# A change to a kernel

A Trainium2 kernel in Tile. Each change is traced through the code before it is run; then its result is given, and at the end why.

## The inputs

From the reference program:

~~~python
D_MODEL = 1024
BATCH = 1
SEQ = 4096
DEPTH = 1
DEC_BATCH = 8
DEC_SEQ = 8
PAST_LEN = 16384
PAGE_SIZE = 128
HEAD_DIM = 64
D_RWKV = D_MODEL // 2
D_ATTN = D_MODEL - D_RWKV
N_RWKV_HEADS = D_RWKV // HEAD_DIM
N_Q_HEADS = D_ATTN // HEAD_DIM
N_KV_HEADS = 2
Q_PER_KV = N_Q_HEADS // N_KV_HEADS
WINDOW = 128
D_DECAY_LORA = 64
D_AAA_LORA = 64
D_PLE = 256
D_SHIFT = 3 * D_RWKV + D_DECAY_LORA + D_AAA_LORA
D_KV = N_KV_HEADS * HEAD_DIM
D_IN = D_SHIFT + D_RWKV + D_ATTN + 2 * D_KV + D_ATTN
NORM_EPS = 1e-6
LNX_EPS = 64e-5
NEG_INF = -1e30
kernel_name = 'hymba_rwkv7_swa_sink_step'
_first_inputs = setup_inputs
_narrow_inputs = setup_inputs
~~~

The reference program's inputs, by name, type and shape:

~~~text
x_prompt: float32 [1, 4096, 1024]
x_sample: float32 [8, 8, 1024]
state_rwkv: float32 [1, 8, 8, 64, 64]
state_shift: float32 [1, 8, 1, 1664]
cache_k: float32 [1, 8, 128, 2, 64]
cache_v: float32 [1, 8, 128, 2, 64]
p_prompt: float32 [1, 1, 4096, 256]
p_sample: float32 [1, 8, 8, 256]
g_norm: float32 [1, 1024]
w_in: float32 [1, 1024, 3456]
mu_shift: float32 [1, 1664]
w0: float32 [1, 512]
w_dec2: float32 [1, 64, 512]
a0: float32 [1, 512]
w_a2: float32 [1, 64, 512]
k_k: float32 [1, 512]
k_a: float32 [1, 512]
r_k: float32 [1, 8, 64]
lnx_w: float32 [1, 512]
lnx_b: float32 [1, 512]
q_norm_w: float32 [1, 64]
k_norm_w: float32 [1, 64]
sinks: float32 [1, 8]
w_out: float32 [1, 1024, 1024]
g_ple: float32 [1, 1024]
w_ple_gate: float32 [1, 1024, 1024]
w_ple_proj: float32 [1, 256, 1024]
~~~

## The kernel

This version passes the check below. Parts that the changes do not touch are left out, as marked.

~~~python
import heapq
from contextlib import ExitStack
import numpy as np
import concourse.bass as bass
import concourse.tile as tile
from concourse import mybir
from concourse.masks import make_identity
from concourse._compat import with_exitstack
F32 = mybir.dt.float32
F32R = mybir.dt.float32r
F16 = mybir.dt.float16
BF16 = mybir.dt.bfloat16
I32 = mybir.dt.int32
U32 = mybir.dt.uint32
# ... lines 15 to 24 left out
GN = 2
AB = 5
SUP = 256
# ... lines 28 to 30 left out
EXP_M_HALF = 0.6065306597126334
RSQRT_MAGIC = 1597463007.0
V_MU = 0
V_W0 = 13
V_A0 = 17
V_KK = 21
V_KA = 25
V_RK = 29
V_GN = 33
V_GP = 41
# ... lines 41 to 54 stand in the diff
def shape_constants():
    r = np.arange(128)[:, None] % 64
    c = np.arange(64)[None, :]
    f = lambda m: np.broadcast_to(m, (128, m.shape[1])).astype(np.float32)
    cm = np.zeros((128, M_ALL), np.float32)
    def put(col, m):
        cm[:, col:col + m.shape[1]] = f(m)
# ... lines 62 to 70 stand in the diff
    for i, b in enumerate((1, 2, 4, 8, 16, 32)):
        put(M_LEV + 64 * i, f((r // (2 * b) == c // (2 * b)) & (r // b != c // b) & (c < r)) - eye)
    t = np.arange(SUP)[None, :]
    put(M_RST, f(t % CH != 0))
    put(M_RSTS, f(c % 8 != 0))
    put(M_IND, (np.arange(128)[:, None] // 64 == np.arange(2)[None, :]))
    put(M_BROW, f(r // 8 == np.arange(8)[None, :]))
    q = np.arange(128)[:, None]
    k = np.arange(128)[None, :]
    am = np.concatenate([k > q, k >= q, k > q % 8, np.arange(8)[None, :] <= q % 8], 1).astype(np.float32)
    return cm, am
class Pools:
    def __init__(self, by_tag, other):
        self.by_tag, self.other = by_tag, other
    def tile(self, shape, dt, tag, **kw):
        return self.by_tag.get(tag, self.other).tile(shape, dt, tag=tag, **kw)
# ... lines 87 to 107 left out
def hybrid_step(ctx: ExitStack, tc: tile.TileContext, I, O):
    nc = tc.nc
    T = I["x"].shape[0]
    NSUP = T // SUP
    NT = T // 128
    vec, act, pool, pe, sync = nc.vector, nc.scalar, nc.gpsimd, nc.tensor, nc.sync
    cst = ctx.enter_context(tc.tile_pool(name="cst", bufs=1))
    drp = ctx.enter_context(tc.tile_pool(name="drp", bufs=1, space=DRAM))
    def bc(ap, n):
        return ap.rearrange("p (a o) -> p a o", o=1).to_broadcast([ap.shape[0], ap.shape[1], n])
    def bcm(ap, n):
        return ap.rearrange("p (o a) -> p o a", o=1).to_broadcast([ap.shape[0], n, ap.shape[1]])
# ... lines 120 to 122 left out
    with tc.high_priority(offset=3000):
        sync.dma_start(vecs, I["vecs"])
    def vcol(c):
        return vecs[:, c:c + 1]
    wsl = ctx.enter_context(tc.tile_pool(name="wsl", bufs=1))
# ... lines 128 to 131 left out
    y_d = [drp.tile([SUP, 512], F32, name=f"y_d{j}") for j in range(NSUP)]
    y_d.append(drp.tile([NS, 512], F32, name="y_ds"))
    q_d = [drp.tile([128, NQ], F32, name=f"q_d{i}") for i in range(NT)]
    q_d.append(drp.tile([NS, NQ], F32, name="q_ds"))
    z_d = [drp.tile([128, DM], F32, name=f"z_d{i}") for i in range(NT)]
    z_d.append(drp.tile([NS, DM], F32, name="z_ds"))
    def together(calls, after=()):
        for i, (out, lhs, rhs) in enumerate(calls):
            ins = pe.matmul(out, lhs, rhs, start=True, stop=True)
            follow(ins, i, after)
    def alternate(a, b):
        return [x for pair in zip(a, b) for x in pair]
    def follow(ins, i, after=()):
# ... lines 145 to 150 left out
    def rsqrt_steps(tmp, x, y, scale, floor_, eps, who=""):
        p, n = x.shape[0], x.shape[1]
        xx = tmp.tile([128, 10], F32, tag="rs_x" + who, name="rs_x", bufs=2)[:p, :n]
        xh = tmp.tile([128, 10], F32, tag="rs_h" + who, name="rs_h", bufs=2)[:p, :n]
        t = tmp.tile([128, 10], F32, tag="rs_t" + who, name="rs_t", bufs=2)[:p, :n]
        a = tmp.tile([128, 10], F32, tag="rs_a" + who, name="rs_a", bufs=2)[:p, :n]
# ... lines 157 to 161 left out
        pool.tensor_scalar(xh, xx, -0.5, 0.0, ALU.mult, ALU.add)
        for it in range(3):
            pool.tensor_tensor(t, a, a, ALU.mult)
            pool.tensor_tensor(t, t, xh, ALU.mult)
            pool.tensor_scalar(t, t, 1.0, 1.5, ALU.mult, ALU.add)
            pool.tensor_tensor(y if it == 2 else a, t, a, ALU.mult)
    def rsqrt_column(tmp, x, y, scale, eps):
        p = x.shape[0]
# ... lines 170 to 176 left out
    def col_max(tmp, ps, mx, out):
        m = tmp.tile([128, 1], F32, tag="cm_m", name="cm_m", bufs=1)
        vec.tensor_reduce(m, mx, AX.X, ALU.max, apply_absolute_value=True)
        vec.tensor_scalar(m, m, 1e-30, None, ALU.max)
        ex = tmp.tile([128, 256], F32, tag="nex", name="cm_x", bufs=1)[:, 0:128]
# ... lines 182 to 184 left out
    def weight_scale(tmp, psum, mx, g, ng, col, post):
        if g is not None:
            m3 = mx.rearrange("p (g k) -> p g k", k=KT)
            vec.tensor_tensor(m3, m3, bcm(g, ng), ALU.mult)
        top = tmp.tile([128, 1], F32, tag="sw_t", name="sw_t", bufs=1)
# ... lines 190 to 192 left out
        gs = tmp.tile([128, KT], F32, tag="sw_g", name="sw_g", bufs=2)
# ... lines 194 to 200 left out
    def split(st, gs, hi, lo):
        act.activation(hi, st, AF.Copy, scale=gs)
        vec.scalar_tensor_tensor(lo, st, gs, hi, ALU.mult, ALU.subtract)
    def resident_weights(tmp, psum, W, src, groups, gcol, temp, cols, post):
        parts, S = {}, []
        for i, (a, b) in enumerate(groups):
# ... lines 207 to 210 left out
            def peak(k, d):
                if k == 0:
                    d["mx"] = tmp.tile([128, KT], F32, tag="sw_r", name="sw_r", bufs=4)
# ... lines 214 to 216 left out
            def convert(k, d, i=i, a=a, b=b):
                st, gs = d[k], d["gs"][:, k:k + 1]
                v = W[k][:, a:b].bitcast(F16)
# ... lines 220 to 226 left out
    def streamed_weights(tmp, psum, src, c0, groups, gcol, col, post, after=None):
# ... lines 228 to 237 left out
        def peak(k, g):
            if not d:
                d["mx"] = tmp.tile([128, 2 * KT], F32, tag="sw_m", name="sw_m", bufs=1)
# ... lines 241 to 249 left out
        def convert(k, g):
            a, b = groups[g]
            st = fetch(k, g)
            w = wsl.tile([128, 512], F32, tag="parts", name="parts", bufs=2).bitcast(F16)[:, 0:2 * (b - a)].rearrange(
# ... lines 254 to 256 left out
            if k % 2 == 0:
                wd[k // 2, g] = drp.tile([128, 2, 2, b - a], F16, name=f"wd{col}_{k}{g}")
# ... lines 259 to 263 left out
    def read_weights(wd, kk, g):
        n = wd[kk, g].shape[-1]
        w = ring().rearrange("p k n -> p (k n)").bitcast(F16)[:, 0:4 * n].rearrange("p (k i n) -> p k i n", k=2, i=2)
# ... lines 267 to 270 left out
    def embed_scales(tmp, psum):
        srcs = [(0, I["pT"], k, a, min(a + 512, T)) for k in range(2) for a in range(0, T, 512)]
        srcs += [(0, I["psT"], k, 0, NS) for k in range(2)]
        srcs += [(1, I["w_proj"], k, a, a + 512) for k in range(2) for a in (0, 512)]
        d, L = {}, []
        first = [min(i for i, x in enumerate(srcs) if x[0] == w) for w in range(2)] + [len(srcs)]
        def peak(i, w, src, k, a, b):
            if not d:
                d["mx"] = tmp.tile([128, 2 * KT + 8], F32, tag="sw_p", name="sw_p", bufs=1)
# ... lines 280 to 282 left out
        def scale():
            top = tmp.tile([128, 2], F32, tag="sw_q", name="sw_q", bufs=1)
# ... lines 285 to 290 left out
        for i, x in enumerate(srcs):
# ... lines 292 to 294 left out
    def phase1():
        with ExitStack() as es:
            sp = [es.enter_context(tc.tile_pool(name=f"p1{n}", bufs=2)) for n in "bcde"]
            ck = es.enter_context(tc.tile_pool(name="p1k", bufs=1))
            pg = es.enter_context(tc.tile_pool(name="p1g", bufs=1, space=PSUM))
            pw = es.enter_context(tc.tile_pool(name="p1w", bufs=1, space=PSUM))
            pm = es.enter_context(tc.tile_pool(name="p1m", bufs=2, space=PSUM))
            pi = es.enter_context(tc.tile_pool(name="p1i", bufs=2, space=PSUM))
            pc = es.enter_context(tc.tile_pool(name="p1h", bufs=1, space=PSUM))
            py = es.enter_context(tc.tile_pool(name="p1y", bufs=1, space=PSUM))
            cm = ck.tile([128, M_END], F32, name="cm")
            sync.dma_start(cm, I["masks"][:, 0:M_END])
# ... lines 307 to 326 stand in the diff
            vec.tensor_scalar(dv[:, 17:21], vecs[:, V_A0:V_A0 + 4], 0.5, None, ALU.mult)
            vec.tensor_scalar(dv[:, 21:25], vecs[:, V_KA:V_KA + 4], 0.5, None, ALU.mult)
# ... lines 329 to 341 stand in the diff
            sync.dma_start(lnb, I["lnx_b"])
            shin = ck.tile([128, NFB, 8], F32, name="shin")
            sync.dma_start(shin, I["shift"])
            carry = ck.tile([128, NFB], F32, name="carry")
            pool.memset(carry, 0.0)
# ... lines 347 to 353 stand in the diff
            for a in range(M_END, M_ALL, 512):
                b = min(a + 512, M_ALL)
# ... lines 356 to 361 stand in the diff
                if i > 1 and k < KT - 1:
                    return None
                if i == 0:
                    tag, bufs = ("AR", AB) if k < AB else ("UV", 3)
                else:
                    tag, bufs = ("TM", "LA")[k // 4] if i == 1 else "Ar", 4
                return sb.tile([128, 512], F32, tag=tag, name="wt", bufs=bufs)
            steps1, W1 = resident_weights(sb, mps, WS, I["w_in"], G1, V_GN, temp1, D1, 1.0 / XS)
            steps2, wdq = streamed_weights(sb, mps, I["w_in"], DSH, G2, V_GN, 2, 1.0 / XS)
            steps3, wdz = streamed_weights(sb, mps, I["w_in"], DSH + NQ, G3, V_GN, 4, 1.0 / XS)
            steps4, wdo = streamed_weights(sb, mps, I["w_out"], 0, G3, None, 6, 0.5, LAST)
            steps5, wdg = streamed_weights(sb, mps, I["w_gate"], 0, G3, V_GP, 8, 1.0 / XS, LAST)
# ... lines 374 to 380 left out
            def group_tile(u, key, shape, bufs):
                g = GD.setdefault(u // GN, {})
                if key not in g:
                    g[key] = sb.tile(shape, F32, tag=key, name=key, bufs=bufs)
# ... lines 385 to 391 left out
            NEXT = dict(zip(ORDER, ORDER[1:]))
            units = [(j, p) for j in range(NSUP + 1) for p in range(4)]
            UD = {}
            SD = {}
            def info(j):
                smp = j == NSUP
                return smp, (NS if smp else SUP), (1 if smp else 4)
            def x_tok(j, h):
                smp, n, nch = info(j)
                n = NS if smp else 128
                if j == ORDER[0]:
                    xt = sb.tile([128, 256], F32, tag="krv"[h % 3], name="xtok", bufs=3)[:n]
                else:
                    xt = sb.tile([128, 256], F32, tag="xtok", name="xtok", bufs=XT)[:n]
                r0 = 0 if smp else j * SUP + 128 * (h // 4)
                sync.dma_start(xt, I["xs" if smp else "x"][r0:r0 + n, 256 * (h % 4):256 * (h % 4) + 256])
                SD.setdefault(j, {})["x", h] = xt
            def x_feat(j, k):
                smp, n, nch = info(j)
                xf = sb.tile([128, 2, SUP], F32, tag="xf", name="xf", bufs=2)[:, :, :n]
                src = I["xsT"] if smp else I["xT"][:, j * SUP:(j + 1) * SUP]
                sync.dma_start(xf, src[128 * k:128 * k + 256].rearrange("(k p) t -> p k t", p=128))
                SD.setdefault(j, {})["xf", k] = xf
            def x_stats(j):
                L = []
                smp, n, nch = info(j)
                d = SD.setdefault(j, {})
                np_ = NS if smp else 128
                nh = 1 if smp else 2
                ss2 = sb.tile([128, 2, 4], F32, tag="ss2", name="ss2")[:np_, :nh]
                ss = sb.tile([128, 2], F32, tag="ss", name="ss")[:np_, :nh]
                def sq(h):
                    act.activation(d["x", h], d["x", h], AF.Square, accum_out=ss2[:, h // 4, h % 4:h % 4 + 1])
# ... lines 425 to 428 left out
                rs = sb.tile([128, 2], F32, tag="rs", name="rs")[:np_, :nh]
                def rstd():
                    vec.tensor_reduce(ss, ss2, AX.X, ALU.add)
                    rsqrt_steps(sb, ss, rs, 1.0 / DM, None, 1e-6)
                L.append((3.0, rstd))
                def spread():
                    ps = pg.tile([128, SUP], F32, tag="g", name="rb_ps")
                    for h in range(nh):
                        ex = sb.tile([128, 128], F32, tag="rex", name="rex", bufs=1)
                        vec.tensor_copy(ex[:np_], rs[:, h:h + 1].to_broadcast([np_, 128]))
                        pe.transpose(ps[:, h * 128:h * 128 + np_], ex[:np_], ident[:np_, :np_])
                    rb = sb.tile([128, SUP], F32, tag="rb", name="rb", bufs=1)[:, :n]
                    act.activation(rb, ps[:, :n], AF.Copy, scale=XS)
                    d["rb"] = rb
                L.append((1.0, spread))
                return L
            def x_split(j, k):
                smp, n, nch = info(j)
                d = SD[j]
                xf, rb = d["xf", k], d["rb"]
                t, bufs = ("s", 4) if smp else ("", XB)
                xh = sb.tile([128, 2, n], F16, tag="xh" + t, name="xh", bufs=bufs)
                xl = sb.tile([128, 2, n], F16, tag="xl" + t, name="xl", bufs=bufs)
                vec.tensor_tensor(xf, xf, bcm(rb, 2), ALU.mult)
                act.activation(xh, xf, AF.Copy)
                vec.tensor_tensor(xl, xf, xh, ALU.subtract)
                for i in range(2):
                    d["xh", k + i], d["xl", k + i] = xh[:, i], xl[:, i]
                if k + 4 < KT:
                    x_feat(j, k + 4)
            def gemm(j, blk, fin):
                smp, n, nch = info(j)
                st = {}
                def part(k):
                    if k == 0:
                        st["ps"] = pg.tile([128, SUP], F32, tag="g", name="g_ps")[:, :n]
                    xh, xl = SD[j]["xh", k], SD[j]["xl", k]
                    pos = 0 if blk == 12 else 3 * (blk % 4) + (2, 1, 3)[blk // 4]
                    grp = max(pos - 1, 0) // 3
                    wh, wl = W1[k, grp]
                    c = 128 * pos - G1[grp][0]
                    cs = slice(c, c + 128)
                    ps = st["ps"]
                    pe.matmul(ps, wh[:, cs], xh, start=k == 0, stop=False)
                    pe.matmul(ps, wh[:, cs], xl, start=False, stop=False)
                    LAST["g"] = pe.matmul(ps, wl[:, cs], xh, start=False, stop=k == KT - 1)
# ... lines 475 to 480 left out
            def shift(j, blk, ps, out):
                smp, n, nch = info(j)
# ... lines 483 to 485 left out
                act.activation(out, ps, AF.Copy, scale=om)
                if smp:
                    pv = ps.rearrange("p (b t) -> p b t", t=8)
                    ov = out.rearrange("p (b t) -> p b t", t=8)
                    vec.scalar_tensor_tensor(ov[:, :, 1:8], pv[:, :, 0:7], mud, ov[:, :, 1:8], ALU.mult, ALU.add)
                    vec.scalar_tensor_tensor(ov[:, :, 0], shin[:, blk, :], mu, ov[:, :, 0], ALU.mult, ALU.add)
                    act.activation(shin[:, blk, :], pv[:, :, 7], AF.Copy, scale=d1)
                else:
                    vec.scalar_tensor_tensor(out[:, 1:n], ps[:, 0:n - 1], mud, out[:, 1:n], ALU.mult, ALU.add)
                    vec.scalar_tensor_tensor(out[:, 0:1], carry[:, blk:blk + 1], mu, out[:, 0:1], ALU.mult, ALU.add)
                    act.activation(carry[:, blk:blk + 1], ps[:, n - 1:n], AF.Copy, scale=d1)
# ... lines 497 to 510 stand in the diff
                        shift(j, blk, ps, t)
# ... lines 512 to 525 stand in the diff
                    act.activation(ta, ps2, AF.Tanh, scale=0.5, bias=dcol(17 + p))
                    d["L"], d["ta"] = th, ta
                    pool.tensor_scalar(th, th, -0.5 * EXP_M_HALF, -0.5 * EXP_M_HALF, ALU.mult, ALU.add)
                L = gemm(j, 12, lora)
                for p in range(4):
                    L += gemm(j, 4 + p, fin(p, "k", 4 + p))
                    L.append((0.0, lambda p=p: dec(p)))
                    L += gemm(j, p, fin(p, "r", p))
                    last = gemm(j, 8 + p, fin(p, "v", 8 + p))
                    L += last
                return L
            def stage_w(j):
                halves = [(j, 0), (j, 1)] + ([(NSUP, 0)] if j == ORDER[0] else [])
                L = []
                def part(k, i, g, st):
                    jj, h = halves[i]
                    d, m = SD[jj], NS if jj == NSUP else 128
                    if k == 0:
                        st["ps"] = pw.tile([128, 512], F32, tag="w", name="w_ps")[:m, :st["n"]]
                    if i == 0 and k % 2 == 0:
                        st["w", k // 2] = read_weights(wdq if g < 2 else wdz, k // 2, g % 2)
                    xh, xl = d["xh", k][:, 128 * h:128 * h + m], d["xl", k][:, 128 * h:128 * h + m]
# ... lines 548 to 550 left out
                    for x, i in ((xh, 0), (xl, 0), (xh, 1)):
                        for a in range(0, st["n"], c):
                            pe.matmul(st["ps"][:, a:a + c], x, w[:, k % 2, i, a:a + c], start=k == 0 and x is xh and i == 0 and a == 0, stop=k == KT - 1 and i == 1 and a + c == st["n"])
                def fin(i, g, st):
# ... lines 555 to 557 left out
                    if g < 2:
                        act.activation(z, st["ps"], AF.Copy, scale=dsc[:m, 2:3])
                    else:
                        act.activation(z, st["ps"], AF.Tanh, scale=dsc[:m, 5:6])
                        vec.scalar_tensor_tensor(z, z, 1.0, st["ps"], ALU.add, ALU.mult)
                    act.dma_start((q_d if g < 2 else z_d)[i][:, a:b], z)
                for g, (a, b) in enumerate(G2 + G3):
                    st = {"n": b - a}
                    for i, (jj, h) in enumerate(halves):
# ... lines 567 to 576 left out
            def stage_c(u):
                j, p = units[u]
                smp, n, nch = info(j)
                d = UD[u]
                nb = 8 if smp else 4
                sg = n // nb
                hw = NS if smp else 128
                nh = 1 if smp else 2
# ... lines 585 to 587 left out
                def s1():
                    sq = sb.tile([128, SUP], F32, tag="fc", name="sq", bufs=2)[:, :n]
# ... lines 590 to 592 left out
                    vec.tensor_tensor_scan(lw, rsts if smp else rst, lw, 0.0, ALU.mult, ALU.add)
# ... lines 594 to 603 left out
                def s3():
# ... lines 605 to 613 left out
                    f = sb.tile([128, SUP], F32, tag="fc", name="fac", bufs=2)[:, :n]
# ... lines 615 to 618 left out
                def s3a():
                    d["k2"] = sb.tile([128, SUP], F32, tag="k2", name="k2", bufs=1)[:, :n]
                L.append((0.0, s3a))
                L.append((1.0, s3))
                def s4():
                    AR = sb.tile([128, 4, 2, CH], F32, tag="AR", name="AR", bufs=AB)
                    BK = sb.tile([128, 4, 2, CH], F32, tag="BK", name="BK", bufs=3)
                    d["AR"], d["BK"] = AR, BK
                    if smp:
# ... lines 628 to 634 left out
                    for q in range(2):
                        qs = slice(64 * q, 64 * q + 64)
                        d["w_ab"].append(pool.tensor_tensor(bk[1 - q][qs], c_seg(d["k2"])[qs], c_seg(d["L"])[qs], ALU.mult))
                    vec.scalar_tensor_tensor(d["r"], d["r"], vcol(V_RK + p), d["k2"], ALU.mult, ALU.mult)
                L.append((1.0, s4))
                def s5():
                    ex = sb.tile([128, 256], F32, tag="nex", name="nex", bufs=1).rearrange(
# ... lines 642 to 644 left out
                    ps = pm.tile([128, SUP], F32, tag="m", name="nb_ps")
# ... lines 646 to 650 left out
                def s6():
                    vec.tensor_tensor(d["ta"], d["ta"], d["k"], ALU.mult)
                    d["w_ab"].append(vec.tensor_tensor(d["art"], c_seg(d["k"]), d["P"][:, :, 0:sg], ALU.mult))
                    for q in range(2):
                        qs = slice(64 * q, 64 * q + 64)
                        d["w_ab"].append(vec.tensor_tensor(d["bk"][q][qs], c_seg(d["ta"])[qs], c_seg(d["L"])[qs], ALU.mult))
                L.append((1.0, s6))
                def s8():
# ... lines 659 to 661 left out
                    bo = group_tile(u, "bo", [128, GN, nch], 3)
                    for q in range(2):
                        os_ = slice(64 - 64 * q, 128 - 64 * q)
                        for h in range(min(nch, 2)):
                            act.activation(bo[os_, h::2], pb[64 * h:64 * h + 64, :nh, q], AF.Copy)
                    d["bo"] = bo
                L.append((1.0, s8))
                def s9():
# ... lines 670 to 674 left out
                    if smp:
                        d["s0"] = (UV.rearrange("p c q f -> p (c q f)")[:, 128:512].rearrange("p (b v) -> p b v", v=64),
                                   d["AR"][:, 1])
                        src = I["srwkv"][p].rearrange("p (b v) -> p b v", v=64)
                        sync.dma_start(d["s0"][0], src[:, 0:6])
                        sync.dma_start(d["s0"][1], src[:, 6:8])
                    for q in range(2):
                        os_ = slice(64 - 64 * q, 128 - 64 * q)
                        for r in range(min(nch, 2)):
                            act.activation(UV[os_, r:nch:2, q, :],
                                                      ps[64 * r:64 * r + 64, :nh, 64 * q:64 * q + 64], AF.Copy)
                L.append((1.0, s9))
                return L
            HALF = [slice(0, 64), slice(64, 128)]
            def stage_d(g):
                us = [g * GN + i for i in range(GN)]
                j = units[us[0]][0]
                smp, n, nch = info(j)
                ds = [UD[u] for u in us]
                d = GD[g]
                nb = GN * nch
                L = []
                def a0():
                    for e in ds:
                        e["LA"] = sb.tile([128, 2, 4, 64], F32, tag="LA", name="LA", bufs=4)
                        e["Ar"] = sb.tile([128, 2, 4, 64], F32, tag="Ar", name="Ar", bufs=4)
                    d["Nf"] = nf[1 if smp else 0]
                L.append((0.0, a0))
                def with_states(e):
                    ps = pi.tile([128, 8, 2, 8], F32, tag="i", name="x_ps")
                    AR = e["AR"]
                    for b in range(8):
                        sv = e["s0"][0][:, b] if b < 6 else e["s0"][1][:, b - 6]
                        for qs in HALF:
                            pe.matmul(ps[qs, b], sv[qs], AR[qs, 0, :, 8 * b:8 * b + 8], start=True, stop=True)
                    act.activation(AR[:, 2].rearrange("p i (b t) -> p b i t", t=8), ps, AF.Copy)
                if smp:
                    for e in ds:
                        L.append((0.5, lambda e=e: with_states(e)))
                def tmat(i):
                    e = ds[i]
                    pss = [pi.tile([128, 4, 128], F32, tag="i", name="t_ps") for q in range(2)]
# ... lines 717 to 729 stand in the diff
                            act.activation(e["LA"][qs, q], e["AR"][qs, :, 0, :], AF.Copy)
                for i in range(GN):
                    L.append((1.76, lambda i=i: tmat(i)))
                def m0():
                    Nf = d["Nf"][:, :nb]
                    M = d["M"] = mbd[:, :, :nb]
                    for q, hs in enumerate(HALF):
                        own = slice(64 * q, 64 * q + 64)
                        act.activation(M[hs, 0, :, own], Nf[hs], AF.Copy)
                        vec.tensor_tensor(M[hs, 1, :, own], Nf[hs], M[hs, 0, :, own], ALU.subtract)
                    DG = sb.tile([128, 2, GN * 4, 64], F16, tag="DG", name="DG", bufs=2)[:, :, :nb]
                    vec.tensor_tensor(DG[:, 1], Nf, bcm(mg1, nb), ALU.mult)
                    d["DG"] = DG
                L.append((1.2, m0))
                def tmt(e):
                    ps = pm.tile([128, 4, 128], F32, tag="m", name="bk_ps")
                    for c in range(nch):
                        pe.transpose(ps[:, c, :], e["BK"][:, c].rearrange("p a t -> p (a t)"), ident)
                    e["TM"] = sb.tile([128, 4, 2, 64], F32, tag="TM", name="TM", bufs=4)
                    act.activation(e["TM"][:, :nch].rearrange("p c q f -> p c (q f)"), ps[:, :nch], AF.Copy)
                for e in ds:
                    L.append((0.45, lambda e=e: tmt(e)))
                def mm(ps, lhs, rhs, fixed=False):
                    return [(ps[hs, m, :], lhs[hs, m, :], rhs[hs] if fixed else rhs[hs, m, :])
                            for m in range(nb) for hs in HALF]
                def mmd(ps, part, rhs):
                    together([(ps[:, m, :], d["M"][:, part, m], rhs(m)) for m in range(nb)])
                def mm2(ps, lhs1, lhs2, rhs, after):
                    i = 0
                    for m in range(nb):
                        for lhs, first in ((lhs1, True), (lhs2, False)):
                            for hs in HALF:
                                follow(pe.matmul(ps[hs, m, :], lhs[hs, m, :], rhs[hs, m, :], start=first, stop=not first),
# ... lines 763 to 766 left out
                def f16t(tag, bufs):
                    return sb.tile([128, GN * 4, 64], F16, tag=tag, name=tag, bufs=bufs)[:, :nb]
                def lev1():
                    ps = psn()
                    mmd(ps, 0, lambda m: eye16)
                    vec.tensor_tensor(d["DG"][:, 0], ps, bcm(msk[1], nb), ALU.mult)
                L.append((0.6, lev1))
                def levz(b):
# ... lines 775 to 777 left out
                    vec.tensor_tensor(Z, ps, bcm(msk[b], nb), ALU.mult)
                    d["Z"] = Z
                def levd(b):
                    DG, Z = d["DG"], d["Z"]
                    DN = sb.tile([128, 2, GN * 4, 64], F16, tag="DG", name="DG", bufs=2)[:, :, :nb]
                    p0, p1 = psn("dg_ps"), psn("dg_ps")
                    together(alternate(mm(p1, Z, DG[:, 1]), mm(p0, DG[:, 1], Z)))
                    act.activation(DN[:, 0], p0, AF.Copy)
                    act.activation(DN[:, 1], p1, AF.Copy)
                    d["DG"] = DN
                levels = (2, 4) if smp else (2, 4, 8, 16, 32)
# ... lines 789 to 792 left out
                def lastd():
# ... lines 794 to 796 left out
                    act.activation(d["D6"], ps, AF.Copy)
                L.append((0.6, lastd))
                def nz():
# ... lines 800 to 805 left out
                    vec.tensor_tensor(Zf, ps, bcm(mfin, nb), ALU.mult)
                    d["Zf"] = Zf
                L.append((1.2, nz))
                def lastg():
                    ps = psn()
                    together(mm(ps, d["D6"], eye16, fixed=True))
                    d["G6"], d["Zh"], d["Zl"] = f16t("G6", 1), f16t("Z", 3), f16t("Zl", 1)
                    d["w_z"] = [act.activation(d["G6"], ps, AF.Copy)]
                    act.activation(d["Zh"], d["Zf"], AF.Copy)
                    d["w_z"].append(vec.tensor_tensor(d["Zl"], d["Zf"], d["Zh"], ALU.subtract))
                L.append((0.6, lastg))
                def ng():
# ... lines 818 to 820 left out
                    act.activation(G, ps, AF.Copy)
# ... lines 822 to 824 left out
            def stage_e(g):
                us = [g * GN + i for i in range(GN)]
                j = units[us[0]][0]
                smp, n, nch = info(j)
# ... lines 829 to 832 left out
                nb = GN * nch
                L = []
                UV, G, P = d["UV"], d["G"], d["Pe"]
                def y0():
                    d["yc"] = sb.tile([128, GN * 4, 64], F32, tag="yc", name="yc", bufs=1)[:, :nb]
                    d["y"] = d["yc"].rearrange("p (i c) f -> p i c f", c=nch)
                    d["ybank"] = py.tile([128, 2, 2, GN, 64], F32, tag="y", name="y_ps")
                    for q, hs in enumerate(HALF):
                        if smp:
                            pool.memset(UV[hs, :, 0, q], 0.0)
                        else:
                            d["w_uv"] = [act.activation(UV[hs, :, 0, q], S[sg][hs], AF.Copy)]
# ... lines 845 to 847 left out
                def u0(c):
                    ps = chunk_ps("u0_ps")
                    together([(ps[hs, i], e["LA"][:, q, c], UV[:, i, c, q])
                              for i, e in enumerate(ds) for q, hs in enumerate(HALF)], d["w_uv"])
                    us_ = sb.tile([128, GN, 64], F32, tag="us", name="us", bufs=1)
                    act.activation(us_, ps, AF.Copy)
                    d["us"] = us_
                def u1(c):
                    ps = chunk_ps("u1_ps")
                    d["yps"] = d["ybank"][:, c % 2]
                    together(alternate([(ps[hs, i], G[hs, i * nch + c, :], d["us"][hs, i])
                                        for i in range(GN) for hs in HALF],
                                       [(d["yps"][HALF[1 - q], 0, i], e["AR"][hs, c, 1, :], UV[hs, i, c, q])
                                        for i, e in enumerate(ds) for q, hs in enumerate(HALF)]))
                    for q, hs in enumerate(HALF):
                        d["w_uv"] = [act.activation(UV[hs, :, c, q], ps[hs], AF.Copy)]
                def st_(c):
                    ps = chunk_ps("s_ps")
                    together(alternate([(ps[hs, i], e["TM"][:, c, q], UV[:, i, c, q])
                                        for i, e in enumerate(ds) for q, hs in enumerate(HALF)],
                                       [(d["yps"][HALF[1 - q], 1, i], e["Ar"][:, q, c], UV[:, i, c, q])
                                        for i, e in enumerate(ds) for q in range(2)]), d["w_uv"])
                    t = sb.tile([128, GN, 64], F32, tag="sp", name="sp", bufs=1)
                    vec.tensor_tensor(t, ps, S[sg], ALU.add)
                    if c + 1 < nch:
                        for q, hs in enumerate(HALF):
                            d["w_uv"] = [vec.tensor_tensor(UV[hs, :, c + 1, q], t[hs], bc(P[hs, :, c], 64), ALU.mult)]
# ... lines 875 to 877 left out
                def yy(c):
                    act.activation(d["y"][:, :, c], d["yps"][:, 0], AF.Copy)
                    vec.tensor_tensor(d["y"][:, :, c], d["y"][:, :, c], d["yps"][:, 1], ALU.add)
                def sample(i):
                    e, p = ds[i], pairs[i]
                    LA, Ar, AR, BK, TM = (e[x] for x in ("LA", "Ar", "AR", "BK", "TM"))
# ... lines 884 to 886 left out
                    for q in range(2):
                        pe.matmul(ps[HALF[q]], LA[:, q, 0], uv[:, 0, q], start=True, stop=False)
                    for q in range(2):
                        qs, X = HALF[q], AR[HALF[q], 2]
                        pe.matmul(ps[qs], X[:, 0], ident[qs, qs], start=False, stop=True)
# ... lines 892 to 933 left out
                def n2():
# ... lines 935 to 938 left out
                    rs = sb.tile([128, GN * 4], F32, tag="yrs", name="yrs")[:, :nb]
# ... lines 940 to 942 left out
                def n3():
# ... lines 944 to 946 left out
                    for q in range(2):
                        os_ = HALF[1 - q]
# ... lines 949 to 954 left out
                    for i, p in enumerate(pairs):
                        cs, ms = slice(64 * p, 64 * p + 64), slice(i * nch, i * nch + nch)
# ... lines 957 to 1014 left out
            for j in ORDER:
                smp = j == NSUP
# ... lines 1017 to 1051 left out
    def phase_b():
        with ExitStack() as es:
            sp = [es.enter_context(tc.tile_pool(name=f"p2{n}", bufs=2)) for n in "naoh"]
# ... lines 1055 to 1057 left out
            class One:
                def tile(self, shape, dt, name):
                    return sp[0].tile(shape, dt, name=name, bufs=1)
            ck = One()
# ... lines 1062 to 1134 left out
            def stage_n(i):
# ... lines 1136 to 1138 left out
                def ssq():
                    sq = sb.tile([128, 640], F32, tag="sq", name="sq", bufs=1)[:n]
                    act.activation(sq, d["qkv"][:, 0:640], AF.Square)
                    ss = sb.tile([128, 16], F32, tag="ss", name="ss")[:n, :10]
# ... lines 1143 to 1199 left out
                def f():
                    d["qT"] = sb.tile([128, 8, 128], F16, tag="qT", name="qT")
                    sync.dma_start_transpose(out=d["qT"], in_=d["q16"].rearrange("p h a d -> p (h a d)"))
                    d["kT"] = sb.tile([128, 2, 2, 128], F16, tag="kT", name="kT", bufs=3)
                    sync.dma_start_transpose(out=d["kT"].rearrange("p g h t -> p (g h) t"),
                                             in_=d["k16"].rearrange("p g h a d -> p (g h a d)"))
# ... lines 1206 to 1221 left out
                        pp = pq.tile([128, 4, 128], F32, tag="sp", name="sp_ps")
# ... lines 1223 to 1288 left out
            def stage_s():
# ... lines 1290 to 1293 left out
                def kv():
# ... lines 1295 to 1307 left out
                    qs = sb.tile([128, 8, 4, 8], F32, tag="Pc", name="qs")
# ... lines 1309 to 1340 left out
                def pv():
# ... lines 1342 to 1359 left out
                    os_ = wsl.tile([128, 512], F32, tag="prep", name="osm", bufs=2)[:, 0:256].rearrange("p (b t) -> p b t", t=64)
# ... lines 1361 to 1383 left out
            def gemm(get, nk, n, L, fin):
                st = {}
                def part(k):
                    if k == 0:
                        st["ps"] = pg.tile([128, 512], F32, tag="g", name="g_ps")[:n]
                    h, l, wh, wl = get(k)
                    pe.matmul(st["ps"], h, wh, start=k == 0, stop=False)
                    pe.matmul(st["ps"], h, wl, start=False, stop=False)
                def low(k):
                    h, l, wh, wl = get(k)
# ... lines 1394 to 1401 left out
            def stage_o(i):
# ... lines 1403 to 1425 left out
                def fin(c):
                    def f(ps):
                        cs = slice(512 * c, 512 * c + 512)
                        if c == 0:
                            d["h"] = sb.tile([128, DM], F32, tag="h", name="h")[:n]
                        vec.scalar_tensor_tensor(d["h"][:, cs], ps, d["od"], d["x"][:, cs], ALU.mult, ALU.add)
                        if c == 1:
                            ss = sb.tile([128, 2], F32, tag="hs", name="hs")[:n, :1]
                            sq = sb.tile([128, DM], BF16, tag="sh", name="hsq")[:n]
                            act.activation(sq, d["h"], AF.Square, accum_out=ss)
                            rs = sb.tile([128, 2], F32, tag="hr", name="hr")[:n, :1]
                            rsqrt_column(sb, ss, rs, 1.0 / DM / XS / XS, 1e-6 / XS / XS)
                            d["th"], d["tl"] = split(d["h"], rs, n)
                            psplit()
# ... lines 1440 to 1443 left out
            def stage_h(i):
# ... lines 1445 to 1448 left out
                    def f(ps):
                        d["g", c] = sb.tile([128, 512], F32, tag="gt", name="gt")[:n]
                        act.activation(d["g", c], ps, AF.Tanh, scale=dsc[:n, 9:10])
                    return f
                def ple(c):
                    def f(ps):
                        cs = slice(512 * c, 512 * c + 512)
                        t = d["g", c]
                        vec.scalar_tensor_tensor(t, t, 1.0, ps, ALU.add, ALU.mult)
                        vec.scalar_tensor_tensor(t, t, dsc[:n, 18:19], d["h"][:, cs], ALU.mult, ALU.add)
                        dst = O["ys"] if i == NT else O["y"][i * 128:(i + 1) * 128]
                        sync.dma_start(dst[:, cs], t)
# ... lines 1461 to 1483 left out
def build(nc, shapes_in, shapes_out):
    I = {k: nc.dram_tensor(f"in_{k}_dram", s, F32, kind="ExternalInput").ap() for k, s in shapes_in.items()}
# ... lines 1486 to 1551 left out
~~~

## The check

Each version is built for the chip and then run in the instruction-level simulator with its race detector on. The run must end, and the outputs must be finite and agree with the reference within bounds. A version can fail by a data race, a semaphore race, a deadlock, NaN or inf, wrong values, a read of memory that it has not written, or a refusal by the build. The simulator fills memory that was never written with NaN and refuses most reads of bytes that still belong to an earlier tile. Tile gives a tile its slot at its first write; tiles of one tag take their slots in the order in which the code first writes them, while other ready work may be reordered; a deadlock over slots is found when the kernel is built.

## Change 1, to the kernel above

~~~diff
--- before.py
+++ after.py
@@ -41,14 +41,16 @@
 V_QN = 49
 NVEC = 50
 M_LR = 0
-M_LRS = 128
-M_EYE = 256
-M_FIN = 320
-M_G1 = 384
-M_IND = 448
+M_LRS = 64
+M_IND = 128
 M_BROW = M_IND + 2
 M_END = M_BROW + 8
-M_LEV = M_END
+M_LRU = M_END
+M_LRSU = M_LRU + 64
+M_EYE = M_LRSU + 64
+M_FIN = M_EYE + 64
+M_G1 = M_FIN + 64
+M_LEV = M_G1 + 64
 M_RST = M_LEV + 6 * 64
 M_RSTS = M_RST + SUP
 M_ALL = M_RSTS + NS
@@ -62,9 +64,9 @@
     eye = f(r == c)
     seg = f(r // 8 == c // 8)
     put(M_LR, f(r < c))
-    put(M_LR + 64, f(r <= c))
+    put(M_LRU, f(r <= c))
     put(M_LRS, f(r < c) * seg)
-    put(M_LRS + 64, f(r <= c) * seg)
+    put(M_LRSU, f(r <= c) * seg)
     put(M_EYE, eye)
     put(M_FIN, f(c < r) - eye)
     put(M_G1, f((r // 2 == c // 2) & (r < c)) - eye)
@@ -307,20 +309,15 @@
             cm16 = ck.tile([128, M_ALL - M_END], F16, name="cm16")
             def mk(c, w=64):
                 return cm[:, c:c + w]
-            mlr, mlrs = mk(M_LR, 128), mk(M_LRS, 128)
-            eye, mfin, mg1 = mk(M_EYE), mk(M_FIN), mk(M_G1)
             mk16 = lambda c, w: cm16[:, c - M_END:c - M_END + w]
+            mlr, mlrs = (mk(M_LR), mk16(M_LRU, 64)), (mk(M_LRS), mk16(M_LRSU, 64))
+            eye16, mfin, mg1 = mk16(M_EYE, 64), mk16(M_FIN, 64), mk16(M_G1, 64)
             msk = {b: mk16(M_LEV + 64 * i, 64) for i, b in enumerate((1, 2, 4, 8, 16, 32))}
             rst, rsts = mk16(M_RST, SUP), mk16(M_RSTS, NS)
             ind2, brow = mk(M_IND, 2), mk(M_BROW, 8)
             nf = [ck.tile([128, GN * (4 if i == 0 else 1), 64], F32, name=f"nf{i}") for i in range(2)]
-            for t in nf:
-                pool.memset(t, 0.0)
-                vec.tensor_tensor(t, t, bcm(eye, t.shape[1]), ALU.subtract)
             mbd = ck.tile([128, 2, GN * 4, 128], F16, name="mbd")
             pool.memset(mbd, 0.0)
-            eye16 = ck.tile([128, 64], F16, name="eye16")
-            vec.tensor_copy(eye16, eye)
             dv = ck.tile([128, 42], F32, name="dv")
             vec.tensor_scalar(dv[:, 0:13], vecs[:, V_MU:V_MU + 13], -1.0, 1.0, ALU.mult, ALU.add)
             vec.tensor_scalar(dv[:, 13:17], vecs[:, V_W0:V_W0 + 4], 0.5, None, ALU.mult)
@@ -329,13 +326,14 @@
             vec.tensor_scalar(dv[:, 25:29], vecs[:, V_KA:V_KA + 4], -0.5, 1.0, ALU.mult, ALU.add)
             def dcol(c):
                 return dv[:, c:c + 1]
-            wlh = ck.tile([128, 512], F32R, name="wlh")
-            wll = ck.tile([128, 512], F32R, name="wll")
-            wl = sp[0].tile([128, 512], F32, tag="z", name="wl")
-            sync.dma_start(wl[0:64], I["w_dec2"])
-            sync.dma_start(wl[64:128], I["w_a2"])
-            act.activation(wlh, wl, AF.Copy)
-            vec.tensor_tensor(wll, wl, wlh.bitcast(F32), ALU.subtract)
+            wlr = []
+            for x in ("w_dec2", "w_a2"):
+                w2 = ck.tile([128, 512], F32R, name=x)
+                wl = sp[0].tile([128, 512], F32, tag="z", name="wl")
+                sync.dma_start(wl[0:64], I[x])
+                act.activation(w2[0:64], wl[0:64], AF.Copy)
+                vec.tensor_tensor(w2[64:128], wl[0:64], w2[0:64].bitcast(F32), ALU.subtract)
+                wlr.append(w2)
             lnw = ck.tile([128, 256], F32, name="lnw")
             sync.dma_start(lnw, I["lnx_w"])
             lnb = ck.tile([128, 256], F32, name="lnb")
@@ -347,7 +345,7 @@
             G1 = [(0, 512), (512, 896), (896, 1280), (1280, DSH)]
             G2 = [(0, 384), (384, NQ)]
             mps = lambda: pm.tile([128, 128], F32, tag="m", name="cm_ps")
-            tags = [("z sw_m sw_t sw_g sw_r sw_p sw_q cm_m rex xtok xf ss2 ss rs rb xh xl xhs xls rs_x rs_h rs_t rs_a lor t1 t2", sp[0]),
+            tags = [("z sw_m sw_t sw_g sw_r sw_p sw_q cm_m rex xtok xf ss2 ss rs rb xh xl xhs xls rs_x rs_h rs_t rs_a t10 t11 t20 t21", sp[0]),
                     ("k r v L ta fc nk rs_xc rs_hc rs_tc rs_ac k2 P nex", sp[1]),
                     ("BK DG Z D6 Zf G6 Zl", sp[2])]
             sb = Pools({t: p for names, p in tags for t in names.split()}, sp[3])
@@ -356,6 +354,9 @@
                 t = sb.tile([128, 512], F32, tag="z", name="mt")
                 sync.dma_start(t[:, 0:b - a], I["masks"][:, a:b])
                 vec.tensor_copy(cm16[:, a - M_END:b - M_END], t[:, 0:b - a])
+            for t in nf:
+                pool.memset(t, 0.0)
+                vec.tensor_tensor(t, t, bcm(eye16, t.shape[1]), ALU.subtract)
             LAST = {}
             D1 = (0, 10, 12, 14)
             def temp1(i, k):
@@ -497,14 +498,19 @@
             def stage_b(j):
                 smp, n, nch = info(j)
                 def lora(ps):
-                    lr = sb.tile([128, SUP], F32, tag="lor", name="lor", bufs=1)[:, :n]
+                    lr = sb.tile([128, SUP], F32, tag="nex", name="lor", bufs=1)[:, :n]
                     shift(j, 12, ps, lr)
                     act.activation(lr[0:64], lr[0:64], AF.Tanh)
-                    t1 = sb.tile([128, SUP], F32R, tag="t1", name="t1", bufs=1)[:, :n]
-                    t2 = sb.tile([128, SUP], F32R, tag="t2", name="t2", bufs=1)[:, :n]
-                    act.activation(t1, lr, AF.Copy)
-                    vec.tensor_tensor(t2, lr, t1.bitcast(F32), ALU.subtract)
-                    SD[j]["lor"] = t1, t2
+                    SD[j]["lor"] = []
+                    for i, hs in enumerate((slice(0, 64), slice(64, 128))):
+                        t1 = sb.tile([128, SUP], F32R, tag=f"t1{i}", name="t1", bufs=1)[:, :n]
+                        t2 = sb.tile([128, SUP], F32R, tag=f"t2{i}", name="t2", bufs=1)[:, :n]
+                        os_ = slice(64 - 64 * i, 128 - 64 * i)
+                        act.activation(t1[hs], lr[hs], AF.Copy)
+                        act.activation(t1[os_], lr[hs], AF.Copy)
+                        vec.tensor_tensor(t2[hs], lr[hs], t1[hs].bitcast(F32), ALU.subtract)
+                        vec.tensor_tensor(t2[os_], lr[hs], t1[hs].bitcast(F32), ALU.subtract)
+                        SD[j]["lor"].append((t1, t2))
                 def fin(p, key, blk):
                     def f(ps):
                         t = sb.tile([128, SUP], F32, tag=key, name=key, bufs=3)[:, :n]
@@ -512,14 +518,13 @@
                         UD.setdefault(4 * j + p, {})[key] = t
                     return f
                 def dec(p):
-                    t1, t2 = SD[j]["lor"]
                     d = UD[4 * j + p]
                     ps = pm.tile([128, SUP], F32, tag="m", name="d_ps")[:, :n]
                     ps2 = pm.tile([128, SUP], F32, tag="m", name="a_ps")[:, :n]
                     cs = slice(p * 128, p * 128 + 128)
-                    for i, (w, t) in enumerate(((wlh, t1), (wlh, t2), (wll, t1))):
-                        for o, hs in ((ps, slice(0, 64)), (ps2, slice(64, 128))):
-                            pe.matmul(o, w[hs, cs], t[hs], start=i == 0, stop=i == 2)
+                    for o, w, ts in zip((ps, ps2), wlr, SD[j]["lor"]):
+                        for i, t in enumerate(ts):
+                            pe.matmul(o, w[:, cs], t, start=i == 0, stop=i == 1)
                     th = sb.tile([128, SUP], F32, tag="L", name="L")[:, :n]
                     act.activation(th, ps, AF.Tanh, scale=0.5, bias=dcol(13 + p))
                     ta = sb.tile([128, SUP], F32, tag="ta", name="ta")[:, :n]
@@ -717,13 +722,13 @@
                     together([(pss[q][:, c, :], e["BK"][qs, c].rearrange("p a t -> p (a t)"),
                                e["AR"][qs, c].rearrange("p a t -> p (a t)"))
                               for c in range(nch) for q, qs in reversed(list(enumerate(HALF)))], e["w_ab"])
-                    mk_ = mlrs if smp else mlr
+                    mk0, mk1 = mlrs if smp else mlr
                     for q, qs in enumerate(HALF):
                         os_, ps = HALF[1 - q], pss[q]
-                        vec.copy_predicated(d["Nf"][qs, i * nch:(i + 1) * nch], bcm(mk_[qs, 0:64].bitcast(U32), nch),
+                        vec.copy_predicated(d["Nf"][qs, i * nch:(i + 1) * nch], bcm(mk0[qs].bitcast(U32), nch),
                                             ps[qs, :nch, 0:64])
-                        vec.tensor_tensor(e["LA"][os_, q, :nch], ps[os_, :nch, 0:64], bcm(mk_[os_, 0:64], nch), ALU.mult)
-                        vec.tensor_tensor(e["Ar"][:, q, :nch], ps[:, :nch, 64:128], bcm(mk_[:, 64:128], nch), ALU.mult)
+                        vec.tensor_tensor(e["LA"][os_, q, :nch], ps[os_, :nch, 0:64], bcm(mk0[os_], nch), ALU.mult)
+                        vec.tensor_tensor(e["Ar"][:, q, :nch], ps[:, :nch, 64:128], bcm(mk1, nch), ALU.mult)
                         if smp:
                             pool.memset(e["LA"][qs, q, :nch], 0.0)
                         else:
~~~

### Trace

1. The hunks, in order.
   - Mask columns: M_LRS 64, M_IND 128, M_BROW 130, M_END 138, M_LRU 138, M_LRSU 202, M_EYE 266, M_FIN 330, M_G1 394, M_LEV 458.
   - `shape_constants`: the `r <= c` masks move to M_LRU and M_LRSU.
   - Setup: `mlr`/`mlrs` become pairs; `eye16`, `mfin`, `mg1` become slices of `cm16`; the `nf` init and the `eye16` tile leave this place.
   - Weights: `wlh`/`wll` become two F32R tiles `w_dec2`, `w_a2`, through two "z" tiles.
   - Tag list: lor, t1, t2 go; t10, t11, t20, t21 come.
   - The `nf` init now follows the mask loop.
   - `lora`: `lr` takes tag "nex"; four operand tiles replace two.
   - `dec`: four K=128 matmuls replace six K=64 ones, on `ps` and `ps2` of tag "m".
   - `tmat`: the masks are the pair's members.

2. Mask columns. Do ranges overlap or leave a gap? M_LR covers 0:64, M_LRS 64:128, M_IND 128:130, M_BROW 130:138. Then come 138:202, 202:266, 266:330, 330:394, 394:458, levels 458:842, M_RST 842:1098, and M_RSTS 1098:1162 with NS = 64. `put(M_IND, ...)` is two wide and `put(M_BROW, ...)` eight wide, so neither spills. M_ALL stays 1162, so the host array keeps its shape.

3. Load of `cm16`. It is [128, 1024]. `for a in range(M_END, M_ALL, 512)` gives a = 138 (b = 650) and a = 650 (b = 1162). Each trip fills a 512-column "mt" and writes columns 0:512, then 512:1024. `mk16(M_LRU, 64)` is 0:64, `eye16` is 128:192, `mfin` 192:256, `mg1` 256:320, and `rsts` ends at 1024. Every column is written and no slice leaves the tile. The values are -1, 0 and 1, exact in fp16.

4. Is `eye16` read before it is written? The `nf` loop stands after the mask loop, in which trip a = 138 writes its columns. For `nf0` the operand is [128, 8, 64]. `t - eye16` gives -1 on the diagonal and 0 elsewhere, as before. The old F32 `eye` has no remaining use in the printed lines. A use in left-out lines cannot be tested here.

5. Operand types. `vec.tensor_tensor(DG[:, 1], Nf, bcm(mg1, nb))` now has an F32 and an F16 input, both in SBUF from partition 0. The Trainium skill says VectorE computes in FP32 internally and fixes equal start quadrants as the concern for two SBUF inputs; these are equal. For `Zf` and `Ar` the other input is PSUM, so each has one PSUM input only. The predicate still comes from F32 `cm`: `mk0[qs].bitcast(U32)` is 64 words wide, with 1.0 as a nonzero word. Had it been taken from `cm16` the bitcast would halve the width, but `mlr[0]` is `mk(M_LR)`.

6. Mask meaning in `tmat`. Non-sample: `mk0` is r < c and `mk1` is r <= c. Sample: both are multiplied by `seg`. `LA` uses `mk0[os_]` against `ps[os_]`, and `Ar` uses all 128 partitions. These are the values formerly held by columns 0:64 and 64:128 of `mlr`/`mlrs`.

7. Weight tiles. Do the two `ck` tiles share a slot, as bufs is 1 and both stay live? They carry names "w_dec2" and "w_a2" with no tag. The rule "default tag = variable name" would be a fault here, if the explicit name did not distinguish tiles. `nf0`/`nf1`, made by one expression in the same pool and both kept, depend on the explicit name as the key. The new pair has distinct names too, so it takes two slots.

8. Weight contents. `sync.dma_start(wl[0:64], I[x])` fills the only half that is read. `act.activation(w2[0:64], wl[0:64], ...)` writes the high part. `vec.tensor_tensor(w2[64:128], wl[0:64], w2[0:64].bitcast(F32), ...)` writes the low part. Is a Vector output at partition 64 from inputs at 0 legal? The refusal in the Trainium skill's Vector engine page compares the start partitions of SBUF inputs, and its held model treats the output quadrant separately, adding only a wait for earlier instructions. Both inputs start at 0 and the span is 64 partitions, so the shift is no refusal or hang by that page. All 128 rows are written before any matmul.

9. `lora`, i = 0: hs = 0:64, os_ = 64:128. ACT writes `t1[0:64]` and `t1[64:128]` from `lr[0:64]`; Vector writes both halves of `t2` from `lr[0:64] - t1[0:64]`. i = 1: hs = 64:128, os_ = 0:64, with sources `lr[64:128]` and `t1[64:128]`. Each Vector input pair starts in one quadrant, so no hanging pair forms. Rows and columns 0:n are filled in all four tiles, including n = 64. `tanh` touches only `lr[0:64]`, before the split.

10. `dec` arithmetic. With rows [Wh; Wl] against [th; th] and then [tl; tl], the sum is Wh·th + Wl·th + Wh·tl + Wl·tl. The old code had the first three; the last is a tiny correction toward the exact product. `zip` pairs `ps` with w_dec2 and lor[0], and `ps2` with w_a2 and lor[1]. p = 0 uses columns 0:128, p = 3 uses 384:512. Contraction is 128 on both operands and the output is [128, n], n at most 256, inside one bank.

11. PSUM flags. `start=i == 0, stop=i == 1` runs on `ps` to its end, then on `ps2`. The Trainium skill says a first_mm clears the whole bank's bits on its quadrants. `ps` and `ps2` are distinct live "m" tiles, each padded to its own bank, so neither clears the other's bits.

12. "nex" shared by `lr`, `cm_x` and the s5 tile, one slot. Could a live tile be held across another's first write? `lr` is created, shifted, split and last read inside one `lora` call; the later `SD[j]["lor"]` stores only t1 and t2. The s5 `ex` and `col_max`'s `ex` are locals of their calls, and no printed line stores them. Each is 256 F32 columns, so slot size is unchanged. Program order puts all of one user's accesses before the next user's first write, so the releases form no cycle. The shared slot costs overlap only. Left-out lines 642 to 650 are not guessed at.

13. t10 to t21, bufs 1. They are read by dec(0) to dec(3), all in `stage_b(j)`'s list, before the next j's `lora`. This is the lifetime that the former t1/t2 had. Their tags are mapped to `sp[0]`, matching `f"t1{i}"` and `f"t2{i}"`.

14. "z" slots. Two `wl`, then two `mt`, each done within its own trip, rotate through bufs 2. No `wl` is kept.

15. Space per partition: before, 1832 + 1408 + 128 + 4096 + 1024 + 2048 = 10536 bytes. After, 552 + 2048 + 4096 + 4096 = 10792. Growth is 256 bytes. The total cannot be formed from the printed tiles, so this stays a small open risk.

16. Weighing. The riskiest new access is the partition-shifted split feeding K=128 matmuls. It is closed by `act.activation(t1[os_], lr[hs], AF.Copy)` and `vec.tensor_tensor(t2[os_], lr[hs], t1[hs].bitcast(F32), ALU.subtract)`, which fill the other half before `dec`. What remains is the 256-byte growth and unprinted uses of renamed values. The forecast is that the version passes.

Verdict before the run: it passes the check (chance of passing: 87 in 100).

### Result

The version passed the check. It also gave the right result on a Trainium2 chip.

## Why change 1 passed

A near version read memory that it had not written, or went out of bounds:

~~~text
RuntimeError: Attempt to read data for sbuf tensor cm16_197 (id: 18) accessed memory that's uninitialized
~~~

From that version to this one:

~~~diff
--- before.py
+++ after.py
@@ -317,7 +317,4 @@
             ind2, brow = mk(M_IND, 2), mk(M_BROW, 8)
             nf = [ck.tile([128, GN * (4 if i == 0 else 1), 64], F32, name=f"nf{i}") for i in range(2)]
-            for t in nf:
-                pool.memset(t, 0.0)
-                vec.tensor_tensor(t, t, bcm(eye16, t.shape[1]), ALU.subtract)
             mbd = ck.tile([128, 2, GN * 4, 128], F16, name="mbd")
             pool.memset(mbd, 0.0)
@@ -358,4 +355,7 @@
                 sync.dma_start(t[:, 0:b - a], I["masks"][:, a:b])
                 vec.tensor_copy(cm16[:, a - M_END:b - M_END], t[:, 0:b - a])
+            for t in nf:
+                pool.memset(t, 0.0)
+                vec.tensor_tensor(t, t, bcm(eye16, t.shape[1]), ALU.subtract)
             LAST = {}
             D1 = (0, 10, 12, 14)
~~~

The `r <= c`, eye, `mfin` and `mg1` masks moved out of F32 `cm`, which one DMA fills, into F16 `cm16`, which the loop with `vec.tensor_copy(cm16[:, a - M_END:b - M_END], t[:, 0:b - a])` fills later. The easiest break is a reader traced ahead of that loop. `eye16` is `cm16[:, 128:192]`, and the passing version places `vec.tensor_tensor(t, t, bcm(eye16, t.shape[1]), ALU.subtract)` after the loop. Trip a = 138 has then filled columns 0:512, and a = 650 fills 512:1024, so every column is written.

The near version differs only in where that `nf` loop stands. There it precedes the copies, and the message names the uninitialized `cm16`. Tile draws dependencies from accesses in code order, so a read traced before the write has no producer to wait for. The deciding rule, no read of unwritten memory, comes from the check and the message. The old code was protected by its own `eye`, a slice of `cm`, loaded before the same loop.

The other risks close too. `copy_predicated` keeps a 4-byte mask, because `mk0` is `mk(M_LR)` or `mk(M_LRS)`. Both halves of `t1`, `t2` and of each `w2` are written before the K=128 matmuls, which form Wh·th + Wl·th + Wh·tl + Wl·tl.

The trace in hindsight. The forecast was right. Step 4 decided it: it asked whether `eye16` is read before it is written, and closed on the loop order that the near version breaks. Step 3 supplied the coverage of `cm16`. Recounted, step 15 gives 10536 bytes before, 10792 after, growth 256. Step 16 ranked the partition-shifted split as riskiest; the near run points to the moved `nf` loop instead. The pass settles the space doubt, the separate slots of `w_dec2` and `w_a2` in step 7 as far as results show, and the unprinted uses of renamed values in step 4. Steps 12 and 13 rested partly on left-out lines for the sharing of "nex" and the reuse of t10 to t21; the build and the check bore them out. The reported chip run supports the shifted writes of steps 8 and 9.

To carry over. When a constant moves from a tile filled by an early DMA to one filled by a later copy loop, check that every setup reader of its slices stands after that loop in the code.
